# A change to a kernel

A Trainium2 kernel in raw Bass. Each change is traced through the code before it is run; then its result is given, and at the end why.

## The inputs

From the reference program:

~~~python
D_MODEL = 1024
BATCH = 1
SEQ = 256
DEPTH = 2
HEAD_DIM = 64
GROUP_W = D_MODEL // 4
MIX_W = 4 * GROUP_W
DIFF_HEADS = GROUP_W // HEAD_DIM
DIFF_QK_DIM = HEAD_DIM // 2
CONV_W = GROUP_W
CONV_KERNEL = 31
GMLP_HEADS = GROUP_W // HEAD_DIM
GMLP_W = GROUP_W
CHUNK = 128
FOX_HEADS = GROUP_W // HEAD_DIM
FOX_W = GROUP_W
D_FF = ((8 * D_MODEL // 3 + 127) // 128) * 128
Q_BLOCK = 128
N_MOD = 9
EPS = 1e-6
NEG_INF = -1e30
DIFF_Q0 = 0
DIFF_K0 = DIFF_Q0 + DIFF_HEADS * 2 * DIFF_QK_DIM
DIFF_V0 = DIFF_K0 + DIFF_HEADS * 2 * DIFF_QK_DIM
CONV0 = DIFF_V0 + DIFF_HEADS * HEAD_DIM
GMLP0 = CONV0 + 2 * CONV_W
FOX_Q0 = GMLP0 + 2 * GMLP_W
FOX_K0 = FOX_Q0 + FOX_W
FOX_V0 = FOX_K0 + FOX_W
FOX_F0 = FOX_V0 + FOX_W
IN_COLS = FOX_F0 + FOX_HEADS
DIL_GROUPS = ((128, 1), (512, 4), (2048, 16))
HEADS_PER_DIL_GROUP = 4
N_HEADS_A = HEADS_PER_DIL_GROUP * len(DIL_GROUPS)
N_HEADS_B = 6
N_HEADS_C = 6
N_HEADS = N_HEADS_A + N_HEADS_B + N_HEADS_C
MIX_WIDTH = N_HEADS * HEAD_DIM
def setup_inputs(seed=0):
    out = dict(first_inputs(seed))
    for name, value in second_inputs(seed + 1).items():
        if name != "x":
            out[name + "_2"] = value
    return out
def setup_inputs(seed=0):
    import zlib
    import numpy as np
    out = dict(_drawn_inputs(seed))
    spreads = {}
    factors = {'diff_qk_g': 7.763,
     'diff_out_g': 5.028,
     'conv_b': 7.022,
     'conv_norm_g': 5.49,
     'conv_norm_b': 8.0,
     'gmlp_norm_g': 8.0,
     'gmlp_norm_b': 8.0,
     'gmlp_bs': 3.074,
     'fox_qk_g': 8.0}
    for name, (base, spread) in spreads.items():
        noise = np.random.default_rng([zlib.crc32(name.encode()), seed]).standard_normal(out[name].shape)
        drawn = base * np.exp(spread * noise) if base else spread * noise
        out[name] = jnp.asarray(drawn.astype(out[name].dtype))
    for name, factor in factors.items():
        out[name] = (out[name] * factor).astype(out[name].dtype)
    return out
~~~

## The kernel

This version passes the check below. Parts that the changes do not touch are left out, as marked.

~~~python
from contextlib import ExitStack
import math
import numpy as np
import concourse.bass as bass
from concourse import mybir
F32 = mybir.dt.float32
F32R = mybir.dt.float32r
ALU = mybir.AluOpType
ACT = mybir.ActivationFunctionType
AX = mybir.AxisListType
P = 128
D = 1024
S = 256
L = 2
# ... lines 15 to 39 left out
def constant_tables():
    at, parts = {}, []
    def put(name, a):
        at[name] = sum(p.shape[1] for p in parts)
# ... lines 44 to 51 left out
    put("fold", np.concatenate([np.zeros((P, 96)), r[:, None] % 32 == np.arange(32)[None, :], np.zeros((P, 96))], axis=1))
# ... lines 53 to 72 left out
    before = (k < q).astype(np.float32)
    before = np.concatenate([before[:P, :], before[P:, P:]], axis=1)
# ... lines 75 to 81 left out
    init = [0.8 - 0.6 * math.exp(-0.3 * l) for l in range(L)]
    put("lam_init", np.tile([[x, 1 - x] for x in init], (P, 1, 1)).reshape(P, 2 * L))
# ... lines 84 to 91 left out
class Engine:
    def __init__(self, e, own, plan, old):
        self.e, self.own, self.plan, self.old = e, own, plan, old
        self.part, self.layer, self.count = "pre", None, {}
    def layers(self, block):
        for layer in range(L):
# ... lines 98 to 100 left out
        self.layer = None
# ... lines 102 to 108 left out
    def step(self, mark=None, sem=None, by=1):
        s = sem or self.own
# ... lines 111 to 120 left out
    def at(self, mark=None):
# ... lines 122 to 129 left out
    def _chunks(self, phase, n, one, two):
        layer = self.layer or 0
        return n + (layer * one if phase in ONE else L * one + layer * two)
    def split_chunk(self, phase, i):
        return self._chunks(phase, SPLIT_START[phase] + i, SPLIT_CHUNKS["one"], SPLIT_CHUNKS["two"])
    def freed(self, phase, i, before=False):
# ... lines 136 to 166 left out
def ada_chunk(phase, step, layer):
    c = ADA_AT.get((phase, step))
    if c is None or c >= ADA_CHUNKS and layer + 1 == L:
# ... lines 170 to 174 left out
        layer, c = layer - 1, c + ADA_CHUNKS
# ... lines 176 to 189 left out
def between_heads():
    halves_ = iter([(p, half) for p in range(BEFORE_HEADS, 30) for half in range(2)])
    return [tuple(next(halves_) for _ in range(n)) for n in (3,) * 4 + (2,) * 7 + (1,) * 8]
Z2_BETWEEN = between_heads()
AFTER_F2, AFTER_DN = ("f1", "z2 0"), ("z2 1", "final")
# ... lines 195 to 228 left out
def place_heads(heads):
# ... lines 230 to 237 left out
        before = last.get((kind, i))
        last[kind, i] = frees
        return i, before
    for u, h in enumerate(heads):
        h.u, h.pair = u, u // 2
        if h.kind == "stick":
            h.sb = [take("stick banks", 4, f"copied {h.name} 0")]
            h.tp = [take("tp", SLOTS, f"sp {h.name}"), take("tp", SLOTS, f"arg {h.name}")]
# ... lines 246 to 260 left out
def build(nc, dram, out, at, old):
    plan = Plan()
    with ExitStack() as ctx:
        def sb(name, *shape, dtype=F32):
            return ctx.enter_context(nc.sbuf_tensor(name, [P, *shape], dtype))
        def sem(name):
            return ctx.enter_context(nc.semaphore(name))
# ... lines 268 to 272 left out
        hn, hn_lo = sb("hn", KT, S, dtype=F32R), sb("hn_lo", KT, S, dtype=F32R)
        square, square_sum = sb("square", 2, S), sb("square_sum", S)
        rstd = sb("rstd", S)
        n_const = dram["constants"].shape[1]
        const = sb("const", n_const)
        mod = sb("mod", MOD_TILES)
        der = sb("der", 64)
        cond = sb("cond", KT)
        norm2 = sb("norm2", 40)
        stat = sb("stat", 4, 16)
        small = sb("small", 64)
        ident_r, unseen = sb("ident_r", P, dtype=F32R), sb("unseen", P, dtype=F32R)
        arena_start = sb("arena_start", 80)
        arena = sb("arena", ARENA)
        arena_at = nc.sbuf_base - 4 * ARENA
        def rounded(name, start, *dims):
            assert start + int(np.prod(dims)) <= ARENA
            return nc.alloc_sbuf_tensor_at(name, [P, *dims], dtype=F32R, offset=arena_at + 4 * start)
        def view(start, *dims):
            n = int(np.prod(dims))
            assert start + n <= ARENA
            v = arena[:, start:start + n]
            names = " ".join(f"d{i}" for i in range(len(dims)))
            if len(dims) == 1:
                return v
            return v.rearrange(f"p ({names}) -> p {names}", **{f"d{i}": d for i, d in enumerate(dims[1:], 1)})
        act_tmp = view(ARENA - 1024, 2, 512)
        ada_acc = view(ARENA - 2048, 2, ADA_COLS)
        ada_columns = view(ARENA - 2048, sum(n for _, n in ADA_BATCHES) * 16)
        wf_hi, wf_lo = rounded("wf_hi", 0, KT, P), rounded("wf_lo", KT * P, KT, P)
        wf_parts = rounded("wf_parts", 2 * KT * P, 2, 4 * KT)
        par_at = ARENA - 2048 - L * N_PAR
        par_all = view(par_at, L, N_PAR)
        ada = view(0, 2, 8, ADA_COLS)
        first_ada = (view(0, 8, ADA_COLS), view(4096, 8, ADA_COLS), view(12288, 8, ADA_COLS), view(16384, 4, ADA_COLS),
                     ring[:, 3].rearrange("p (k a) n -> p k (a n)", a=2))
        ada_row = act_tmp[0:1]
        gated = rounded("gated", 8192, FT, 2, S)
        x_rows, x_squares = view(8192 + 2048, 2, D), view(8192 + 2048, KT, S)
        tile1, turned1 = view(0, SLOTS, SCW), view(SLOTS * SCW, SLOTS, SCW)
        o = 2 * SLOTS * SCW
        place = {}
        for name, dims in (("qd", (8, S)), ("kd", (2, S)), ("vd", (2, S)), ("qf", (4, S)), ("kf", (2, S)),
                           ("vf", (2, S)), ("mix", (8, S)), ("fa", (4, S)), ("fb", (S,)), ("yp", (2, 288)), ("cv", (2, S)),
                           ("u", (2, S)), ("vg", (2, S)), ("ft", (3, S)), ("od", (2, S)),
                           ("cg", (2, S)), ("cd", (2, S)), ("qs", (2, 2 * S)), ("rr", (2, 2 * S))):
            place[name] = view(o, *dims)
            o += int(np.prod(dims))
        assert o <= par_at, o
        qd, kd, vd, qf, kf, vf, mix, fa, fb, yp, cv, u_, vg, ft, od, cg, cd, qs, rr = place.values()
        rows = view(8192, L, P)
        rows_cw = view(8192 + 256, L, P)
        rows_ws = view(8192 + 512, L, 4, P)
        rows_n2 = view(8192 + 1536, P)
        rows_c = view(8192 + 1664, P)
        q2 = view(0, 24, S)
        k2 = view(6144, 12, S)
        v2 = view(9216, 2, MIXW2)
        gates = view(12288, 24, S)
        o2 = view(18432, KT, S)
        merged = view(9216, KT, S)
        up2 = rounded("up2", 0, 32, 2, S)
        tile2, turned2 = view(20480, SLOTS, SCW), view(20480 + SLOTS * SCW, SLOTS, SCW)
        by_cos = view(20480, 2, S)
        result, result_rows = view(16384, KT, S), view(0, 2, D)
        def tab(name, n=P, off=0):
            return const[:, at[name] + off:at[name] + off + n]
        ident, ones = tab("ident"), tab("ones")
        norm_total, norm_rstd = bank[:, 4, 0:S], bank[:, 4, S:2 * S]
        normed = bank[:, 5:7, 0:S]
        eps = tab("eps", 1)
        tensor_done, scalar_done = sem("tensor_done"), sem("scalar_done")
        vector_done, pool_done = sem("vector_done"), sem("pool_done")
        weights_used = sem("weights_used")
        silu_done, relu_done = sem("silu_done"), sem("relu_done")
        parts_done = sem("parts_done")
        weights_rounded, weights_split = sem("weights_rounded"), sem("weights_split")
        weights_free = [sem(f"weights_free_{i}") for i in range(RING)]
        weights_in = [sem(f"weights_in_{i}") for i in range(RING)]
        ada_in = [sem("ada_in_0"), sem("ada_in_1")]
# ... lines 353 to 359 stand in the diff
                    "max": vector_done, "sp": vector_done, "neg": vector_done}[mark.split()[0]]
        block = ctx.enter_context(nc.Block())
        assert L == 2
# ... lines 363 to 369 stand in the diff
            eng = Engine(sp, weights_used, plan, old)
            sp.dma_start(x_rows,
                         dram["x"][0].rearrange("(t p) d -> p t d", p=P)).then_inc(x_in, 16)
            def ada_source(layer, c, k0=0, nk=KT):
                return dram["ada_w"][layer, k0 * P:(k0 + nk) * P, c * ADA_COLS:(c + 1) * ADA_COLS] \
                    .rearrange("(k p) n -> p k n", p=P)
            def ada_fill(layer, c):
                n = ada_sums(layer, c)
                if (layer, c) == (0, ADA_FIRST + 1):
                    sp.wait_ge(tensor_done, eng.at("first ada 1"))
                else:
                    sp.wait_ge(ada_summed, n - 1)
                sp.sem_inc(passed[2], 1)
                sp.dma_start(ada[:, c % 2], ada_source(layer, c)).then_inc(ada_in[c % 2], 16)
            def load(dst, src):
                sp.dma_start(dst, src).then_inc(rows_in, 16)
                n_rows[0] += 1
            for c in range(2):
                sp.dma_start(first_ada[c], ada_source(0, c)).then_inc(first_ada_in[c], 16)
            for l in range(L):
                for r, name in ((R_ADA_B, "ada_b"), (R_CONV_B, "conv_b"), (R_CONV_G, "conv_norm_g"),
                                (R_CONV_NB, "conv_norm_b")):
                    src = dram[name][l].rearrange("(k p) -> k p", p=P)
                    load(rows[r:r + src.shape[0], l], src)
                load(rows[R_NORM_G:R_NORM_G + 24, l], dram["norm_g"][l].rearrange("a (k p) -> (a k) p", p=P))
                for r, src, n in ((R_DQ, dram["diff_qk_g"][l, 0:1], 4), (R_DK, dram["diff_qk_g"][l, 1:2], 4),
                                  (R_FQ, dram["fox_qk_g"][l, 0:1], 2), (R_FK, dram["fox_qk_g"][l, 1:2], 2),
                                  (R_DO, dram["diff_out_g"][l:l + 1], 2)):
                    w = P // n
                    load(rows[r:r + 1, l].rearrange("o (a b) -> o a b", a=n),
                         src.rearrange("o (a b) -> o a b", a=1).to_broadcast([1, n, w]))
                load(rows_cw[0:62, l], dram["conv_w"][l].rearrange("j (t p) -> (j t) p", p=P))
                load(rows_ws[:, l], dram["gmlp_ws"][l].rearrange("h t s -> t h s"))
            load(rows_n2[0:16], dram["norm_mix_2"].rearrange("l (k p) -> (l k) p", p=P))
            load(rows_n2[16:32], dram["norm_mlp_2"].rearrange("l (k p) -> (l k) p", p=P))
            load(rows_n2[32:40], dram["norm_final_2"].rearrange("(k p) -> k p", p=P))
            sp.dma_start(first_ada[2], ada_source(0, 2)).then_inc(first_ada_in[2], 16)
            def fill(phase, i, nk, *sources):
                s = slot_of(phase, i)
                sp.wait_ge(weights_free[s], eng.freed(phase, i, before=True))
                sp.sem_inc(passed[2], 1)
                k = 0
                for src in sources:
                    n = src.shape[1]
                    assert k + n <= nk
                    sp.dma_start(ring[:, s, k:k + n, :], src).then_inc(weights_in[s], 16)
                    k += n
            def chunk(w, layer, k0, nk, col):
                return w[layer, k0 * P:(k0 + nk) * P, col:col + 256].rearrange("(k p) n -> p k n", p=P)
            def param_loads():
# ... lines 420 to 427 stand in the diff
                    load(par_all[:, l, O_FB:O_FB + 4], dram["fox_fb"][l:l + 1].to_broadcast([P, 4]))
                    load(par_all[:, l, O_LAM:O_LAM + 128],
                         dram["diff_lambda"][l:l + 1].rearrange("o a b -> o (a b)").to_broadcast([P, 128]))
                    yield
                    bs = par_all[:, l, O_BS:O_BS + 256].rearrange("p (i t) -> p i t", i=2)
                    for j in range(4):
                        load(bs[64 * (j % 2):64 * (j % 2) + 64, j // 2],
                             dram["gmlp_bs"][l, j:j + 1].to_broadcast([64, P]))
                    yield
                    for k, name in ((0, "gmlp_norm_g"), (1, "gmlp_norm_b")):
                        load(par_all[:, l, O_GG + k * 256:O_GG + (k + 1) * 256],
                             dram[name][l:l + 1].to_broadcast([P, 256]))
                    yield
                    load(par_all[:, l, O_WF:O_WF + 32].rearrange("p (k h) -> p k h", k=KT),
                         dram["w_in"][l, :, FOX_F0:FOX_F0 + 4].rearrange("(k p) h -> p k h", p=P))
                    yield
            params = param_loads()
            fill("f1in", 0, 8, chunk(dram["ffn1_w_in"], 0, 0, 8, 0))
            for half in range(2):
# ... lines 447 to 454 stand in the diff
                                continue
                        if s == "f1" and layer == 0 and (p, r) == (1, 1):
                            sp.wait_ge(tensor_done, eng.at("first ada row 3"))
                        fill(s + "in", 2 * p + r, 8, chunk(w_in, layer, 0, 8, 256 * p + r * D_FF))
                    of = ada_chunk(s + "in", p, layer)
                    if of:
                        ada_fill(*of)
                for i in range(16):
# ... lines 463 to 468 stand in the diff
                ffn("f1", dram["ffn1_w_in"], dram["ffn1_w_out"], layer)
                for _, chunks, col, _ in Z_UNITS:
                    for j, i in enumerate(chunks):
                        nk = 8 // len(chunks)
                        fill("z", i, nk, chunk(dram["w_in"], layer, nk * j, nk, col))
                for i in range(4):
                    fill("o", i, 8, chunk(dram["w_out"], layer, 0, 8, 256 * i))
                ffn("f2", dram["ffn2_w_in"], dram["ffn2_w_out"], layer)
            for layer in eng.layers("two"):
                for _, chunks, col, _ in Z2_UNITS:
                    for j, i in enumerate(chunks):
                        nk = 8 // len(chunks)
                        fill("z2", i, nk, chunk(dram["w_in_2"], layer, nk * j, nk, col))
                for i in range(4):
                    fill("y", i, 8, chunk(dram["w_out_a_2"], layer, 0, 2, 256 * i),
                         chunk(dram["w_out_b_2"], layer, 0, 3, 256 * i), chunk(dram["w_out_c_2"], layer, 0, 3, 256 * i))
                for i in range(4):
                    fill("wo", i, 8, chunk(dram["w_o_2"], layer, 0, 8, 256 * i))
                for i in range(16):
                    fill("up", i, 8, chunk(dram["w_up_2"], layer, 0, 8, 256 * i))
                for i in range(16):
                    k0, nk = DN_PARTS[i % 4]
                    fill("dn", i, nk, chunk(dram["w_down_2"], layer, k0, nk, 256 * (i // 4)))
            for t in range(2):
                for j in range(2):
                    sp.wait_ge(scalar_done, eng.at(f"result {t} {j}"))
                    sp.dma_start(out[0, t * P:(t + 1) * P, 512 * j:512 * (j + 1)],
                                 result_rows[:, t, 512 * j:512 * (j + 1)]).then_inc(stored, 16)
            sp.wait_ge(stored, 64)
        @block.gpsimd
        def _(pool):
            eng = Engine(pool, pool_done, plan, old)
            def split(phase, i):
                r, q = slot_of(phase, i), split_slot(phase, i)
                for half, done in enumerate((weights_split, weights_free[r])):
                    k0, n = halves(phase, i)[half]
                    ks = slice(half * 4, half * 4 + n)
                    pool.wait_ge(weights_rounded, eng.split_chunk(phase, i) * 2 + half + 1)
                    pool.tensor_tensor(w_lo[:, q, ks], ring[:, r, k0:k0 + n], w_hi[:, q, ks], ALU.subtract) \
                        .then_inc(done, 1)
            for layer in eng.layers("one"):
                for phase in ("f1in", "f1out", "z", "f2in", "f2out"):
                    for i in range(ONE[phase]):
                        split(phase, i)
            for layer in eng.layers("two"):
                for phase in ("z2", "up", "dn"):
                    for i in range(TWO[phase]):
                        split(phase, i)
            eng._close()
        @block.tensor
        def _(pe):
            eng = Engine(pe, tensor_done, plan, old)
            mm = pe.matmul
            for slot in weights_free:
                pe.sem_inc(slot, 1)
            pe.sem_inc(weights_used, eng.step(None, weights_used, 4))
            def turn(dst, src, mark=None):
                n = src.shape[0]
                i = pe.transpose(dst, src, ident[0:n, 0:n])
                if mark:
                    i.then_inc(tensor_done, eng.step(mark))
            def terms(out, w, w_lo, x, x_lo, token_major, start, stop):
                for i, (a, b) in enumerate(((w, x), (w, x_lo), (w_lo, x))):
                    if token_major:
                        a, b = b, a
                    last = mm(out, a, b, start=start and i == 0, stop=stop and i == 2)
                return last
            def half_ready(phase, i, half):
                if half == 0:
                    pe.wait_ge(weights_split, eng.split_chunk(phase, i) + 1)
                else:
                    pe.wait_ge(weights_free[slot_of(phase, i)], eng.freed(phase, i))
            def product(phase, chunks, outs, token_major=False, free=(), first=None, part=(0, 1)):
                for by, mark in free:
                    pe.wait_ge(by, eng.at(mark))
                def cols(c):
                    return (slice(0, 256), slice(c * P, (c + 1) * P)) if token_major \
                        else (slice(c * P, (c + 1) * P), slice(0, S))
                for i in chunks:
                    q = split_slot(phase, i)
                    for half, (k0, n) in enumerate(halves(phase, i)):
                        if half not in part:
                            continue
                        half_ready(phase, i, half)
                        for k in range(n if first else 0):
                            kx, kw = k_tiles(phase, i)[0] + k0 + k, half * 4 + k
                            pe.wait_ge(scalar_done, eng.at(f"hi {first} {kx}"))
                            for c in range(2):
                                ws = cols(c)[0]
                                mm(outs[c], w_hi[:, q, kw, ws], hn[:, kx], start=kx == 0 and c == 0, stop=False)
                                mm(outs[c], w_lo[:, q, kw, ws], hn[:, kx], start=False, stop=False)
                            pe.wait_ge(vector_done, eng.at(f"split {first} {kx}"))
                            for c in range(2):
                                last = mm(outs[c], w_hi[:, q, kw, cols(c)[0]], hn_lo[:, kx],
                                          start=False, stop=kx == KT - 1 and c == 1)
                        for c, k in [] if first else [(c, k) for c in range(2) for k in range(n)]:
                            ws, xs = cols(c)
                            kx, kw = k_tiles(phase, i)[0] + k0 + k, half * 4 + k
                            last = terms(outs[c], w_hi[:, q, kw, ws], w_lo[:, q, kw, ws], hn[:, kx, xs],
                                         hn_lo[:, kx, xs], token_major, kx == 0 and c == 0, kx == KT - 1 and c == 1)
                        last.then_inc(weights_used, eng.step(f"used {phase} {i}" if half else
                                                             f"half used {phase} {i}", weights_used))
            def out_product(phase, chunks, x, outs, done, free, last_x):
                total = sum(k_tiles(phase, i)[1] for i in chunks)
                for i in chunks:
                    q = split_slot(phase, i)
                    if last_x and i == chunks[-1]:
                        pe.wait_ge(parts_done, eng.at(last_x))
                    for half, (k0, n) in enumerate(halves(phase, i)):
                        half_ready(phase, i, half)
                        for c in range(2):
                            if i == chunks[0] and half == 0:
                                for by, mark in free[c:c + 1]:
                                    pe.wait_ge(by, eng.at(mark))
                            ws = slice(c * P, (c + 1) * P)
                            for k in range(n):
                                kx, kw = k_tiles(phase, i)[0] + k0 + k, half * 4 + k
                                last = terms(outs[c], w_hi[:, q, kw, ws], w_lo[:, q, kw, ws], x[:, kx, 0], x[:, kx, 1],
                                             False, kx == 0, kx == total - 1)
                            if c == 1:
                                last.then_inc(weights_used, eng.step(f"used {phase} {i}" if half else
                                                                     f"half used {phase} {i}", weights_used))
                            elif half and i == chunks[-1]:
                                last.then_inc(tensor_done, eng.step(done))
            def plain_product(phase, i, x, outs, done, ks=(), free=(), ready={}, begun=()):
                s = slot_of(phase, i)
                ks = ks or [k for k in range(KT) if k not in begun]
                ends = len(ks) + len(begun) == KT
                for c in range(2):
                    for by, mark in free[c:c + 1]:
                        pe.wait_ge(by, eng.at(mark))
                    if c == 0:
                        pe.wait_ge(weights_in[s], eng.arrived(phase, i))
                    for j, k in enumerate(ks):
                        if c == 0 and k in ready:
                            pe.wait_ge(vector_done, eng.at(ready[k]))
                        last = mm(outs[c], ring[:, s, k, c * P:(c + 1) * P], x[:, k, :],
                                  start=not begun and j == 0, stop=ends and j == len(ks) - 1)
                    if ends and c == 1:
                        last.then_inc(weights_free[s], 1)
                    elif ends:
                        last.then_inc(tensor_done, eng.step(done))
            def norm_sum(n):
                pe.wait_ge(vector_done, eng.at(f"added {n} 5"))
                mm(norm_total, ones, square_sum[:], start=True, stop=False)
                for k in (6, 7):
                    pe.wait_ge(scalar_done, eng.at(f"square {n} {k}"))
                    last = mm(norm_total, ones, square[:, k % 2], start=False, stop=(k == 7))
                last.then_inc(tensor_done, eng.step(f"sum {n}"))
            def ada_reduce(layer, c):
                n, col = ada_sums(layer, c), ada_column(c)
                pe.wait_ge(ada_summed, n + 1)
                for j in range(4):
                    js = slice(j * P, (j + 1) * P)
                    last = mm(bank[:, 7, col + j:col + j + 1], ada_acc[:, n % 2, js], ones[:, 0:1], start=True, stop=True)
                last.then_inc(ada_reduced, 1)
            def ada_fold(layer, batch):
                c, n = ADA_BATCHES[batch]
# ... lines 627 to 632 stand in the diff
                for q in range(4):
                    last = mm(bank[:, 7, 4 * c:4 * (c + n)], tab("fold", P, 96 - 32 * q), sums[:, q],
                              start=(q == 0), stop=(q == 3))
                last.then_inc(ada_reduced, 1)
            pe.wait_ge(tables_in, 32)
            turn(bank[:, 4, 0:KT], rows_c[0:KT], "c turned")
            pe.wait_ge(x_in, 16)
            for k in range(KT):
                for t in range(2):
                    turn(bank[:, k // 2, (k % 2) * S + t * P:(k % 2) * S + (t + 1) * P], x_rows[:, t, k * P:(k + 1) * P],
                         f"x turned {k // 2}" if k % 2 and t else None)
            pe.wait_ge(scalar_done, eng.at("x squares"))
            for k in range(KT):
                last = mm(norm_total, ones, x_squares[:, k], start=(k == 0), stop=(k == KT - 1))
            last.then_inc(tensor_done, eng.step("sum f1"))
            def ada_product(c, parts):
                k = 0
                for i, nk in parts:
                    pe.wait_ge(first_ada_in[i], 16)
                    for j in range(nk):
                        last = mm(bank[0:1, 1, :], cond[:, k:k + 1], first_ada[i][:, j], start=(k == 0), stop=(k == KT - 1))
                        k += 1
                last.then_inc(tensor_done, eng.step(f"first ada row {c}"))
            def ada_turn(c):
                pe.wait_ge(scalar_done, eng.at(f"ada row {c}"))
                col = ada_column(c)
                for j in range(4):
                    last = mm(bank[:, 7, col + j:col + j + 1], ada_row[:, c // 2, j * P:(j + 1) * P], ones[0:1, 0:1],
                              start=True, stop=True)
                last.then_inc(tensor_done, eng.step(f"first ada {c}"))
            ada_product(1, ((1, 8),))
            pe.wait_ge(rows_in, 16 * n_rows_total)
            for l in range(L):
                turn(bank[:, 5, l * P:l * P + N_ROWS], rows[0:N_ROWS, l])
                turn(bank[:, 5, 256 + l * 64:256 + l * 64 + 62], rows_cw[0:62, l])
            turn(bank[:, 5, 384:424], rows_n2[0:40], "rows turned")
            for l in range(L):
                for j in range(4):
                    turn(bank[:, 6 * l, j * P:(j + 1) * P], rows_ws[:, l, j], f"ws turned {l}" if j == 3 else None)
            ada_turn(1)
            ada_reduce(0, 0)
            ada_product(3, ((3, 4), (4, 4)))
            ada_reduce(0, 2)
            ada_turn(3)
            def ffn(s, layer, following):
                for p in range(PAIRS):
                    for r in range(2):
                        b = bank[:, 2 * (p % 2) + r].rearrange("p (c s) -> p c s", c=2)
                        free = ((silu_done, f"{s} hi {p - 2}") if r else (parts_done, f"{s} gated {p - 2}"),)
                        product(s + "in", (2 * p + r,), (b[:, 0], b[:, 1]), first=s if p == r == 0 else None,
                                free=free if p >= 2 else ())
                    if (s, p) in (("f1", 9), ("f2", 8)):
                        ada_fold(layer, 0 if s == "f1" else 2)
                for g in range(4):
                    out_product(s + "out", tuple(range(4 * g, 4 * g + 4)), gated,
                                (bank[:, out_bank(g, 0), 0:S], bank[:, out_bank(g, 1), 0:S]), f"{s} out {g}",
                                ((vector_done, f"h {following} {2 * g - 4}"), (vector_done, f"h {following} {2 * g - 3}"))
                                if g >= 2 else ((parts_done, f"{s} gated {PAIRS - 2}"),) if g == 0 else (),
                                f"{s} gated {PAIRS - 1}" if g == 0 else None)
            def stick_scores(b, q, k):
                mm(b[:, 0:256], k[:, 0:P], q, start=True, stop=False, skip_group_check=True)
                mm(b[:, 256:384], k[:, P:S], q[:, P:S], start=False, stop=False, skip_group_check=True)
                for c0 in (0, 256):
                    last = mm(b[:, c0:c0 + P], ident_r[:], unseen[:], start=False, stop=c0 > 0, skip_group_check=True)
                return last
            def scores(hd, q, k, maps=(0, 1)):
                for m, (qi, ki, _, _) in enumerate(hd.maps):
                    if m not in maps:
                        continue
                    sbk, free = hd.sb[m]
                    if free:
                        pe.wait_ge(done_by(free), eng.at(free))
                    b = bank[:, sbk]
                    if hd.kind == "stick":
                        last = stick_scores(b, q[:, qi], k[:, ki])
                    else:
                        fox = hd.kind == "fox"
                        for c0, c1, n in ((0, P, P), (P, SCW, S)):
                            qq = slice(0, P) if c0 == 0 else slice(P, S)
                            last = mm(b[:, c0:c1], q[:, qi, qq], k[:, ki, 0:n], start=True, stop=not fox)
# ... lines 713 to 715 left out
            def turned(hd, q, k, tile):
                if hd.kind == "stick":
                    b, sp_ = bank[:, hd.sb[0][0]], tile[:, hd.tp[1][0], :]
                    pe.wait_ge(vector_done, eng.at(f"sp {hd.name}"))
# ... lines 720 to 759 left out
            for layer in eng.layers("one"):
                par = par_all[:, layer]
                if layer:
                    norm_sum("f1")
                ffn("f1", layer, "z")
                norm_sum("z")
                ada_fold(layer, 1)
                if layer == 0:
                    pe.wait_ge(params_in, 16 * n_params_total)
# ... lines 769 to 928 left out
        def _(act):
            eng = Engine(act, scalar_done, plan, old)
            f = act.activation
            def load(dst, src):
                act.dma_start(dst, src).then_inc(tables_in, 16)
            load(const[:, 0:first_table], dram["constants"][:, 0:first_table])
            load(rows_c[0:KT], dram["c"].rearrange("o (k p) -> (o k) p", p=P))
# ... lines 936 to 1090 left out
            norm_root("f1")
# ... lines 1092 to 1094 left out
            for layer in eng.layers("one"):
                par = par_all[:, layer]
                if layer:
                    squares_and_norm("f1", "f1in", 0)
                else:
                    norm("f1", "f1in", 0, begun=True, late=((4, 0), (7, 1)))
                ffn("f1", "z")
# ... lines 1102 to 1261 left out
        assert n_params[0] == n_params_total and n_rows[0] == n_rows_total, (n_params, n_rows)
        @block.vector
        def _(dve):
# ... lines 1265 to 1310 left out
            for l in range(L):
# ... lines 1312 to 1316 left out
            for l in range(L):
# ... lines 1318 to 1346 left out
            def ffn(s, gate_at, layer, following):
# ... lines 1348 to 1361 left out
                if s == "f1":
# ... lines 1363 to 1380 left out
            def maxima(hd, tile, maps=(0, 1, 2)):
                st = stat[:, hd.u % 4]
                if hd.kind == "stick":
# ... lines 1384 to 1387 left out
                    stt(sp_, bank[:, hd.sb[0][0], 0:SCW], 0.0, t, ALU.max, ALU.add) \
                        .then_inc(vector_done, eng.step(f"sp {hd.name}"))
# ... lines 1390 to 1478 left out
            for layer in eng.layers("one"):
# ... lines 1480 to 1484 left out
                scale_norm("f1", lambda k: col(der, k), 0)
                ffn("f1", 16, layer, "z")
                dve.wait_ge(vector_done, eng.at())
                gated_scale(8, 32, R_NORM_G + 8).then_inc(vector_done, eng.step())
                if layer == 0:
                    dve.wait_ge(params_in, 16 * n_params_total)
# ... lines 1491 to 1622 left out
            for layer in eng.layers("two"):
# ... lines 1624 to 1706 left out
                for g in range(4):
                    if g:
                        add_squares(AFTER_DN[layer], g - 1)
                    for c in range(2):
# ... lines 1711 to 1717 left out
                        if layer + 1 == L:
# ... lines 1719 to 1723 left out
def kernel(**inputs):
    import concourse.bacc as bacc
    from concourse.bass_utils import run_bass_kernel_spmd
    table, at = constant_tables()
    arrays = {name: np.ascontiguousarray(inputs[name]) for name in IN_NAMES}
    arrays["constants"] = table
    def program(old):
        nc = bacc.Bacc("TRN2", target_bir_lowering=False, num_devices=1)
        dram = {n: nc.dram_tensor(f"in_{n}", a.shape, mybir.dt.from_np(a.dtype), kind="ExternalInput").ap()
                for n, a in arrays.items()}
        out = nc.dram_tensor("out_0", (1, S, D), F32, kind="ExternalOutput").ap()
        return nc, build(nc, dram, out, at, old)
# ... lines 1736 to 1739 left out
~~~

## The check

Each version is built for the chip and then run in the instruction-level simulator with its race detector on. The run must end, and the outputs must be finite and agree with the reference within bounds. A version can fail by a data race, a semaphore race, a deadlock, NaN or inf, wrong values, a read of memory that it has not written, or a refusal by the build. The simulator fills memory that was never written with NaN and refuses most reads of bytes that still belong to an earlier tile.

## Change 1, to the kernel above

~~~diff
--- before.py
+++ after.py
@@ -353,7 +353,7 @@
         first_ada_in = [sem(f"first_ada_in_{i}") for i in range(5)]
         ada_summed, ada_reduced = sem("ada_summed"), sem("ada_reduced")
         x_in, tables_in, rows_in = sem("x_in"), sem("tables_in"), sem("rows_in")
-        params_in, stored = sem("params_in"), sem("stored")
+        params_in, fold_in, stored = sem("params_in"), sem("fold_in"), sem("stored")
         passed = [sem("tensor_passed"), sem("vector_passed"), sem("sync_passed")]
         def done_by(mark):
             return {"turned": tensor_done, "arg": tensor_done, "out": tensor_done, "copied": scalar_done,
@@ -363,7 +363,7 @@
         n_rows = [0]
         n_rows_total = L * (4 + 1 + 5 + 1 + 1) + 3
         n_params = [0]
-        n_params_total = 2 + L * (1 + 4 + 2 + 1 + 1)
+        n_params_total = 3 + L * (1 + 4 + 2 + 1 + 1)
         first_table = at["mix_seen"] + P
         @block.sync
         def _(sp):
@@ -420,8 +420,9 @@
                 def load(dst, src):
                     sp.dma_start(dst, src).then_inc(params_in, 16)
                     n_params[0] += 1
-                middle = (first_table + n_const) // 2
-                for a, b in ((first_table, middle), (middle, n_const)):
+                fold_end = at["fold"] + 224
+                middle = (fold_end + n_const) // 2
+                for a, b in ((first_table, at["fold"]), (fold_end, middle), (middle, n_const)):
                     load(const[:, a:b], dram["constants"][:, a:b])
                     yield
                 for l in range(L):
@@ -447,8 +448,9 @@
                 sp.dma_start(first_ada[3 + half], ada_source(0, 3, 4 * half, 4)).then_inc(first_ada_in[3 + half], 16)
             def ffn(s, w_in, w_out, layer):
                 for p in range(PAIRS):
-                    if s == "f1" and layer == 0 and p > 0:
-                        next(params, None)
+                    if s == "f1" and layer == 0 and p == 1:
+                        sp.dma_start(const[:, at["fold"]:at["fold"] + 224],
+                                     dram["constants"][:, at["fold"]:at["fold"] + 224]).then_inc(fold_in, 16)
                     for r in range(2):
                         if s == "f1" and layer == p == 0:
                             if r == 0:
@@ -463,6 +465,8 @@
                     of = ada_chunk(s + "out", i // 4, layer) if i % 4 == 0 else None
                     if of:
                         ada_fill(*of)
+                    if s == "f1" and layer == 0:
+                        next(params, None)
                     k0, nk = FF_PARTS[i % 4]
                     fill(s + "out", i, nk, chunk(w_out, layer, k0, nk, 256 * (i // 4)))
             for layer in eng.layers("one"):
@@ -627,6 +631,8 @@
                 if batch == 2 and layer + 1 == L:
                     n = 2
                 last_c = c + n - 1
+                if layer == 0 and batch == 0:
+                    pe.wait_ge(fold_in, 16)
                 pe.wait_ge(vector_done, eng.at(f"ada columns {last_c}"))
                 place = c - ADA_FIRST
                 sums = ada_columns[:, 16 * place:16 * (place + n)].rearrange("p (x q) -> p q x", q=4)
~~~

### Trace

1. The hunks in order.
   - Hunk 1 adds the semaphore `fold_in`.
   - Hunk 2 sets `n_params_total` to `3 + L * (1 + 4 + 2 + 1 + 1)`, which is 21 instead of 20.
   - Hunk 3 loads the late columns of `const` as three ranges that leave out `at["fold"]` to `at["fold"] + 224`.
   - Hunk 4 replaces the `next(params, None)` calls at the pairs of f1 with one DMA of the fold columns at p == 1, which increments `fold_in`.
   - Hunk 5 puts `next(params, None)` into the 16-trip loop of the f1 out chunks in layer 0.
   - Hunk 6 adds `pe.wait_ge(fold_in, 16)` in `ada_fold` for layer 0, batch 0.

2. The semaphore. `fold_in` is made with `sem(...)` in the same `ExitStack`, before the block. It has one incrementer, a DMA of 16, and one waiter, for 16. The p == 1 condition with `layer == 0` and `s == "f1"` holds once, because `ffn("f1", ...)` is called once per layer. No other increment can meet this wait, and 16 is the full count of one DMA. The Trainium skill's page on DMA says that only the full 16 means all data has landed. The names declared in `build` are a few dozen plus two per ring slot; one more is a small step against the 256 semaphores on the core, of which some are reserved.

3. The count of parameter loads. The generator issues three const loads. Per layer it issues `fox_fb` 1, `diff_lambda` 1, `gmlp_bs` 4, `gmlp_norm` 2 and `w_in` 1, which is 9. The total is 3 + 2·9 = 21. The waits `16 * n_params_total` become 336, and the assertion `n_params[0] == n_params_total` needs all 21 to be issued.

4. Does the generator run to its end? D_FF is (2730 + 127)//128·128 = 2816, so there are 11 pairs of 256 columns. The former code called `next` for p = 1..10, ten calls, against 2 + 4·2 = 10 yields. Now there are 3 + 8 = 11 yields and 16 calls, i = 0..15. Trip 0 issues the first const range, trip 1 the second and trip 2 the third. Trips 3 to 6 issue layer 0 and trips 7 to 10 issue layer 1, with the `w_in` load of layer 1 at trip 10. Trip 11 ends the generator, and the default `None` absorbs trips 12 to 15. All 21 loads are issued.

5. The ranges. The fold table is 96 + 32 + 96 = 224 columns wide, which matches the 224 of hunk 3. The union of (first_table, fold), fold, (fold end, middle) and (middle, n_const) is the old range, provided the fold table lies strictly after `first_table`. Could `at["fold"]` be at or below `at["mix_seen"] + P`? Then the first range would be empty or reversed, and the build would object. The `put("mix_seen", ...)` line is left out, so this stays open. The printed lines show no such order, and a separate fold load has a purpose only if fold was among the late columns.

6. The fold reader. `tab("fold", P, 96 - 32 * q)` takes offsets 96, 64, 32 and 0, each 128 wide, so columns 0 to 224 of the table. All are written by the one DMA of 128 partitions by 224 floats. The first `ada_fold` call is `ada_fold(layer, 0 if s == "f1" else 2)` at ("f1", 9) in layer 0, and there the new wait stands before the matmuls. Batch 1, batch 2 and layer 1 come later on the same in-order TensorE stream, so the wait covers them.

7. Can the fold wait block for ever? SP issues the fold DMA at the top of p = 1, with only the fill waits of pair 0 and earlier ahead of it. Those depend on ring slots that are freed by earlier work. TensorE reaches the wait after the products of pair 9, which themselves need the fills of chunks 18 and 19, issued by SP later than the fold DMA. No cycle arises.

8. Can the later parameter loads block? TensorE waits on `params_in` only after `ffn("f1", layer, "z")`, `norm_sum("z")` and `ada_fold(layer, 1)`. VectorE waits after its `ffn("f1", ...)` and `gated_scale`. SP at trip 10 stands behind `fill("f1out", 9, ...)`, which waits for freeing of earlier chunks by f1 work. `ada_fill` in the same loop waits on `ada_summed` or on an early tensor mark. None of the printed waits needs a parameter, so SP reaches trip 10. The ScalarE body inside f1 is left out and cannot be checked for a `params_in` wait.

9. Do late loads overwrite anything? `par_all` starts at `ARENA - 2048 - L * N_PAR` and stops where `ada_acc` and `ada_columns` start. The assertion `o <= par_at` keeps the stage-one places below it. `gated` runs from 8192 to 8192 + 22·512 = 19456 and was already being written during the old loads. The write to `par_all` now comes later than the (1, 1) wait `first ada row 3`, as it did before. The const columns have no other printed writer.

10. Does anything read the moved const ranges or `par_all` in the gap, between the old load time and the end of f1? The printed f1 path on TensorE uses `ident`, `ones` and fold. The first two feed the opening transposes and matmuls, before any parameter load, so they are in the early range. VectorE takes its 336 wait before what follows the f1 norm scaling. The producers of `ident_r` and `unseen` are left out, so an unguarded early read there is possible but unsupported.

11. Neighbours of the new instructions. The removed `next` calls carried no waits. The fold DMA is a plain fp32 copy issued from SP into SBUF, which is legal. The new TensorE wait precedes the existing wait on `ada columns`, and neither is replaced.

12. Weighing. No printed line yields a race, a deadlock or an unwritten read. The riskiest new access is the fold matmul at pair 9, closed by `pe.wait_ge(fold_in, 16)`. The remaining doubts are the place of fold against `first_table` and unseen readers on ScalarE or VectorE. The forecast is that the version will pass.

Verdict before the run: it passes the check (chance of passing: 82 in 100).

### Result

The version passed the check.

## Why change 1 passed

A near version failed with a semaphore race:

~~~text
SemaphoreRace: SP (I-96) increments semaphore 128:tables_in from 32 to 48 and is not ordered after PE (I-2444)'s wait for it >= 32, which can be met by Activation (I-18186) (incremented it to 16), Activation (I-18187) (incremented it to 32) and also by Activation (I-18187) (incremented it to 32) and this update: on hardware the wait may pass after either.
~~~

From that version to this one:

~~~diff
--- before.py
+++ after.py
@@ -354,5 +354,5 @@
         ada_summed, ada_reduced = sem("ada_summed"), sem("ada_reduced")
         x_in, tables_in, rows_in = sem("x_in"), sem("tables_in"), sem("rows_in")
-        params_in, stored = sem("params_in"), sem("stored")
+        params_in, fold_in, stored = sem("params_in"), sem("fold_in"), sem("stored")
         passed = [sem("tensor_passed"), sem("vector_passed"), sem("sync_passed")]
         def done_by(mark):
@@ -451,5 +451,5 @@
                     if s == "f1" and layer == 0 and p == 1:
                         sp.dma_start(const[:, at["fold"]:at["fold"] + 224],
-                                     dram["constants"][:, at["fold"]:at["fold"] + 224]).then_inc(tables_in, 16)
+                                     dram["constants"][:, at["fold"]:at["fold"] + 224]).then_inc(fold_in, 16)
                     for r in range(2):
                         if s == "f1" and layer == p == 0:
@@ -633,5 +633,5 @@
                 last_c = c + n - 1
                 if layer == 0 and batch == 0:
-                    pe.wait_ge(tables_in, 48)
+                    pe.wait_ge(fold_in, 16)
                 pe.wait_ge(vector_done, eng.at(f"ada columns {last_c}"))
                 place = c - ADA_FIRST
~~~

The easiest place to break was the completion count of the moved fold load. The near version posted it with `.then_inc(tables_in, 16)`, a semaphore that ScalarE's two opening loads also raise, and PE tests it at the start with `pe.wait_ge(tables_in, 32)`.

The message gives the fault: SP's increment from 32 to 48 is not ordered after PE's wait for 32, nor after both ScalarE increments that the wait counts. One ScalarE load plus the fold load could therefore meet that wait while the other ScalarE load, which brings `rows_c` or the early constants, had not landed.

The passing version declares `fold_in`, ends the DMA with `.then_inc(fold_in, 16)`, and makes `ada_fold` run `pe.wait_ge(fold_in, 16)` for layer 0, batch 0. One DMA raises it by 16 and one wait asks for 16. `tables_in` no longer receives SP's increment.

The deciding rule is that a wait must be met by one set of increments only. The message states it. The Trainium skill's DMA page agrees: two DMAs in flight on one semaphore can fill a count before the first has landed.

The fold matmuls come after that wait on TensorE. The 21 parameter loads are all issued by the 11th of the 16 `next` calls, so the waits for `16 * n_params_total` can be met.

The trace in hindsight. One sentence of step 10 is false. VectorE's wait for 336 does not cover all that follows the f1 norm scaling: `ffn("f1", 16, layer, "z")` and `gated_scale` stand between `scale_norm("f1", ...)` and `dve.wait_ge(params_in, 16 * n_params_total)`, as step 8 has it. Step 2 decided it: one incrementer, one waiter, full count 16.

Recounted: D_FF is 2816, giving 11 pairs; 3 + 2·9 = 21 loads and 336 for the waits; 3 + 8 = 11 yields in 16 calls; `gated` ends at 19456.

Step 7's "only the fill waits of pair 0 and earlier" rests partly on left-out lines, since `ada_fill` stands in the same loop and the entries of `ADA_AT` are not printed. Steps 5, 8 and 10 left open the place of the fold table, a ScalarE wait on parameters inside f1, and early readers of the late tables. The pass settles these for the simulator; no chip run is shown.

To carry over. When a DMA is moved out of a group and needs its own wait, check whether the semaphore it raises has an earlier wait that its increment could help meet; a semaphore of its own, waited for at its full 16, closes that.
